# A change to a kernel

A Trainium2 kernel in Tile for eight cores. Each change is traced through the code before it is run; then its result is given, and at the end why.

## The inputs

From the reference program:

~~~python
D_MODEL = 2048
BATCH = 1
SEQ = 256
DEPTH = 1
CTX_LEN = 256
GRID_W = 64
Q_BLOCK = 128
ROPE_THETA = 10000.0
EPS = 1e-6
ADA_CHUNKS = 6
A_HEADS = 16
A_KV_HEADS = 4
A_HEAD_DIM = 128
B_HEADS = 8
B_HEAD_DIM = 64
B_V_DIM = 2 * B_HEAD_DIM
A_Q = A_HEADS * A_HEAD_DIM
A_KV = A_KV_HEADS * A_HEAD_DIM
B_QK = B_HEADS * 2 * B_HEAD_DIM
B_V = B_HEADS * B_V_DIM
KV_WIDTH = 2 * A_KV + B_QK + B_V
IN_WIDTH = KV_WIDTH + A_Q + B_QK + 2 * D_MODEL
D_FF = -(-8 * D_MODEL // (3 * 256)) * 256
kernel_name = "hybrid_gqa_diffattn_prefix_dit_block"
_drawn_inputs = setup_float32
def setup_float32(seed: int = 0) -> dict:
    key = jax.random.key(0)
    ks = jax.random.split(key, 24)
    f32 = jnp.float32
    L = DEPTH
    def w(k, shape, fan_in, s=1.0):
        return jax.random.normal(k, shape, f32) * (s * fan_in ** -0.5)
    def gain(k, shape):
        return 1.0 + 0.05 * jax.random.normal(k, shape, f32)
    return {
        'x': jax.random.normal(ks[0], (BATCH, SEQ, D_MODEL), f32),
        'c': jax.random.normal(ks[1], (BATCH, D_MODEL), f32),
        'ctx': jax.random.normal(ks[2], (BATCH, CTX_LEN, D_MODEL), f32),
        'c_ctx': jax.random.normal(ks[3], (D_MODEL,), f32),
        'w_ada': w(ks[4], (L, D_MODEL, ADA_CHUNKS * D_MODEL), D_MODEL, 0.5),
        'b_ada': 0.02 * jax.random.normal(ks[5], (L, ADA_CHUNKS * D_MODEL), f32),
        'norm1_g': gain(ks[6], (L, D_MODEL)),
        'w_in': w(ks[7], (L, D_MODEL, IN_WIDTH), D_MODEL),
        'q_norm_a': gain(ks[8], (L, A_HEAD_DIM)),
        'k_norm_a': gain(ks[9], (L, A_HEAD_DIM)),
        'q_norm_b': gain(ks[10], (L, B_HEAD_DIM)),
        'k_norm_b': gain(ks[11], (L, B_HEAD_DIM)),
        'lam_q1': 0.1 * jax.random.normal(ks[12], (L, B_HEAD_DIM), f32),
        'lam_k1': 0.1 * jax.random.normal(ks[13], (L, B_HEAD_DIM), f32),
        'lam_q2': 0.1 * jax.random.normal(ks[14], (L, B_HEAD_DIM), f32),
        'lam_k2': 0.1 * jax.random.normal(ks[15], (L, B_HEAD_DIM), f32),
        'subln_g': gain(ks[16], (L, B_V_DIM)),
        'w_br_a': w(ks[17], (L, A_Q, D_MODEL), A_Q),
        'w_br_b': w(ks[18], (L, B_V, D_MODEL), B_V),
        'w_out': w(ks[19], (L, D_MODEL, D_MODEL), D_MODEL),
        'norm2_g': gain(ks[20], (L, D_MODEL)),
        'w_ff_gate': w(ks[21], (L, D_MODEL, D_FF), D_MODEL),
        'w_ff_up': w(ks[22], (L, D_MODEL, D_FF), D_MODEL),
        'w_ff_down': w(ks[23], (L, D_FF, D_MODEL), D_FF),
    }
def setup_float32(seed=0):
    import zlib
    import numpy as np
    out = dict(_drawn_inputs(seed))
    spreads = {}
    factors = {'norm1_g': 8.0,
     'q_norm_a': 8.0,
     'k_norm_a': 8.0,
     'q_norm_b': 8.0,
     'k_norm_b': 8.0,
     'lam_q1': 8.0,
     'lam_k1': 4.166,
     'lam_q2': 64.0,
     'lam_k2': 8.0,
     'subln_g': 7.505,
     'norm2_g': 3.681}
    for name, (base, spread) in spreads.items():
        noise = np.random.default_rng([zlib.crc32(name.encode()), seed]).standard_normal(out[name].shape)
        drawn = base * np.exp(spread * noise) if base else spread * noise
        out[name] = __import__('jax').numpy.asarray(drawn.astype(out[name].dtype))
    for name, factor in factors.items():
        out[name] = (out[name] * factor).astype(out[name].dtype)
    return out
def setup_inputs():
    return {k: jnp.asarray(v).astype(jnp.bfloat16) for k, v in setup_float32(0).items()}
~~~

## The kernel

This version passes the check below. Parts that the changes do not touch are left out, as marked.

~~~python
import math
import numpy as np
import ml_dtypes
import concourse.bass as bass
from concourse import mybir
BF = mybir.dt.bfloat16
F32 = mybir.dt.float32
F16 = mybir.dt.float16
AF = mybir.ActivationFunctionType
ALU = mybir.AluOpType
AX = mybir.AxisListType
C8 = ("core_a", "core_b", "hbm")
EPS = 1e-6
GROUPS = [list(range(8))]
LIMIT = 4
def input_shard_spec():
    return {
# ... lines 18 to 23 left out
        "w_ff_down": (None, C8, None),
    }
def _rope_tables():
    def ang(hd):
        nf = hd // 4
        freqs = (10000.0 ** (-np.arange(nf, dtype=np.float32) / nf)).astype(np.float32)
        row = np.repeat(np.arange(4, dtype=np.float32), 64)
        col = np.tile(np.arange(64, dtype=np.float32), 4)
        return np.concatenate([row[:, None] * freqs, col[:, None] * freqs], axis=-1)
    a, b = ang(128), ang(64)
    t = np.concatenate([np.cos(a), np.sin(a), np.cos(b), np.sin(b)], axis=-1).astype(np.float32)
    return np.ascontiguousarray(t.reshape(2, 128, 192).transpose(1, 0, 2))
def kernel(tc, ins, outs):
    nc = tc.nc
    V, A, P, T, S = nc.vector, nc.scalar, nc.gpsimd, nc.tensor, nc.sync
    SYNC = mybir.DependencyInfo(mybir.DependencyClass.Sync, mybir.DependencyReason.DATA)
    NOSYNC = mybir.DependencyInfo(mybir.DependencyClass.NoSync, mybir.DependencyReason.DATA)
    hist = []
    def wd(dst, src):
        d = S.dma_start(out=dst, in_=src)
        if len(hist) >= 8:
            tc.add_manual_dep(d.ins, hist[-LIMIT].ins.name, SYNC, reason="bound the loads in flight")
        hist.append(d)
        return d
# ... lines 48 to 53 stand in the diff
         tc.sbuf_pool(name="tmp", bufs=2) as tmp, \
         tc.psum_pool(name="ps", bufs=4) as psp, \
         tc.psum_pool(name="pp", bufs=4) as ppp:
        def bank(name="pb"):
            return psp.tile([128, 512], F32, tag="b", name=name)
        def bankp(name="pp"):
            return ppp.tile([128, 512], F32, tag="p", name=name)
        def bankb(name="pbb"):
            return psp.tile([128, 1024], BF, tag="b", name=name)
        def bankbp(name="ppb"):
            return ppp.tile([128, 1024], BF, tag="p", name=name)
        def bankh(name="pbh"):
            return psp.tile([128, 1024], F16, tag="b", name=name)
# ... lines 67 to 74 stand in the diff
        hT = hbuf[:, 0:4096].bitcast(F16).rearrange("p (k n) -> p k n", k=16)
# ... lines 76 to 85 stand in the diff
                send(*a, **k)(block_collective=block)
            sv = cst.tile([128, 128], BF, name="sv")
            tgb = cst.tile([128, 1024], F32, name="tgb")
            xc = tgb[:, 0:512].bitcast(BF).rearrange("p (i d) -> p i d", i=2)
            xcn = tgb[:, 512:1024].bitcast(F16).rearrange("p (i d) -> p i d", i=2)
            tg = tgb[:].rearrange("p (a j n) -> p a j n", a=2, j=2)
            sq2 = cst.tile([128, 2, 256], F32, name="sq2")
            sqb = cst.tile([128, 2, 256], BF, name="sqb")
            onec = cst.tile([128, 1], BF, name="onec")
            xst = sq2[:].rearrange("p j n -> p (j n)").bitcast(F16).rearrange("p (i k n) -> p i k n", i=2, k=16)
            scr = cst.tile([128, 2, 384], F32, name="scr")
            act = scr[:].rearrange("p t n -> p (t n)").bitcast(BF).rearrange("p (k n) -> p k n", k=6)
            TA = cst.tile([128, 2, 2, 2, 128], F32, name="TA")
            wl = TA[:].rearrange("p a b c d -> p (a b c d)").bitcast(BF).rearrange("p (k g c) -> p k g c", k=16, g=2)
            ident = cst.tile([128, 128], BF, name="ident")
# ... lines 101 to 103 left out
            ones = cst.tile([128, 128], F32, name="ones")
            rope = scr[:].rearrange("p t n -> p (t n)")[:, 0:384].rearrange("p (t n) -> p t n", t=2)
            gv = cst.tile([1, 768], BF, name="gv")
            gq = cst.tile([128, 384], F32, name="gq")
            sg = cst.tile([128, 128], F32, name="sg")
            onesb = cst.tile([1, 128], BF, name="onesb")
# ... lines 110 to 114 left out
            m1 = cst.tile([128, 2, 2, 2], F32, name="m1")
            xo = cst.tile([128, 2, 256], BF, name="xo")
            def warm(n, bk=bankp):
                pw_ = bk("warm")
                for _ in range(n):
                    T.matmul(pw_[:], identh[:], xst[:].rearrange("p i k n -> p (i k n)")[:, 0:512], start=True, stop=True)
            pid = S.partition_id()
            S.dma_start(out=xc[:, 0, :], in_=ins["x"][0, bass.ds(pid * 32, 32), :].rearrange("n (q d) -> (n q) d", q=4))
            bav = ins["b_ada"][0].rearrange("(c r j q) -> c r j q", c=6, r=8, j=2)
            wada = ins["w_ada"][0].rearrange("(k p) c -> p k c", p=128)
            def load_ada(ch, step=4):
                w = slot()[:, 0:4096].rearrange("p (k c) -> p k c", k=16)
                for k in range(0, 16, step):
                    wd(w[:, k:k + step, :], wada[:, k:k + step, bass.ds(pid * 256 + 2048 * ch, 256)])
                return w
            wa = {0: load_ada(0)}
            for j in range(2):
                S.dma_start(out=sv[50 + 6 * j:56 + 6 * j, :], in_=bav[:, bass.ds(pid, 1), j, :].rearrange("c r q -> (c r) q"))
            S.dma_start(out=sv[48:50, :], in_=ins["norm2_g"][0].rearrange("(r j q) -> r j q", r=8, j=2)[bass.ds(pid, 1), :, :].rearrange("r j q -> (r j) q"))
            wa[1] = load_ada(1)
            m1_done = []
            def ada_mv(w, ch, out2):
                for j in range(2):
                    pm = bank("pm")
                    for k in range(16):
                        T.matmul(pm[:, 0:2], w[:, k, 128 * j:128 * j + 128], sc[:, k, :], start=(k == 0), stop=(k == 15))
                    e_ = V.tensor_scalar(out=out2[j], in0=pm[:, 0:2], scalar1=svT[:, 50 + 6 * j + ch:51 + 6 * j + ch], scalar2=None, op0=ALU.add)
                    m1_done.append(e_)
# ... lines 143 to 146 left out
            def coff(base, kind):
                if kind == "q":
                    return pid * 256 + base
                if kind == "h":
                    return (pid >> 1) * 128 + base
                return pid * 128 + base
            wB, wA = {}, {}
            def load_wi(segs, dst, width, parts, kk):
                ds = []
                for k0, n in parts:
                    w = slot()[:, 0:n * width].rearrange("p (k c) -> p k c", k=n)
                    for a in range(0, n, kk):
                        m = min(kk, n - a)
                        for o, w_, base, kind in segs:
                            ds.append(wd(w[:, a:a + m, o:o + w_], win[:, k0 + a:k0 + a + m, bass.ds(coff(base, kind), w_)]))
                    for k in range(n):
                        dst[k0 + k] = w[:, k, :]
                return ds
            EN = mybir.EngineType
            with tc.manual_schedule(engines={EN.PE, EN.DVE, EN.Activation, EN.Pool, EN.SP}):
                V.memset(mhalf[:], -0.5)
                V.memset(ones[:], 1.0)
                V.memset(onesb[:], 1.0)
                V.memset(onec[:], 1.0)
                A.dma_start(out=sv[0:16, :], in_=ins["c"][0].rearrange("(k p) -> k p", p=128))
                A.dma_start(out=sv[16:32, :], in_=ins["c_ctx"][:].rearrange("(k p) -> k p", p=128))
                A.dma_start(out=ident[:], in_=ident_d[:])
                A.dma_start(out=xc[:, 1, :], in_=ins["ctx"][0].rearrange("n (q d) -> (n q) d", q=4))
# ... lines 175 to 177 left out
                P.dma_start(out=sv[32:48, :], in_=ins["norm1_g"][0].rearrange("(k p) -> k p", p=128))
                for nm, o, w_ in (('q_norm_a', 0, 128), ('k_norm_a', 128, 128), ('q_norm_b', 256, 64), ('k_norm_b', 320, 64), ('subln_g', 384, 128), ('lam_q1', 512, 64), ('lam_k1', 576, 64)):
                    P.dma_start(out=gv[:, o:o + w_], in_=ins[nm][:, :])
                pv = bankb()
                T.transpose(pv[:, 0:32], sv[0:32, :], ident[0:32, 0:32])
                V.tensor_copy(svT[:, 0:32], pv[:, 0:32])
                A.activation(th[:], svT[:, 0:32], AF.Tanh, scale=0.5)
                ssq = cst.tile([128, 2], F32, name="ssq")
                jk = hbuf[:, 0:1024].bitcast(F32)
                jk2 = hbuf[:, 1024:2048].bitcast(F32)
                V.scalar_tensor_tensor(out=jk[:, 0:512], in0=xc[:, 0, :], scalar=1.0, in1=xc[:, 0, :], op0=ALU.mult, op1=ALU.mult, accum_out=ssq[:, 0:1])
                A.activation(jk2[:, 0:512], xc[:, 1, :], AF.Square, accum_out=ssq[:, 1:2])
                V.tensor_scalar(out=th[:], in0=th[:], scalar1=0.5, scalar2=0.5, op0=ALU.mult, op1=ALU.add)
                V.tensor_tensor(out=sc[:].rearrange("p k c -> p c k"), in0=th[:].rearrange("p (c k) -> p c k", c=2),
                                in1=svT[:, 0:32].rearrange("p (c k) -> p c k", c=2), op=ALU.mult)
                psq = bank("psq")
                T.matmul(psq[:, 0:2], grp[:], ssq[:], start=True, stop=True)
                rsx = cst.tile([128, 2], F32, name="rsx")
                V.tensor_scalar(out=rsx[:], in0=psq[:, 0:2], scalar1=1.0 / 2048, scalar2=EPS, op0=ALU.mult, op1=ALU.add)
                P.tensor_tensor(out=rsx[:], in0=rsx[:], in1=mhalf[:, 0:2], op=ALU.pow)
                V.tensor_scalar(out=xcn[:, 0, :], in0=xc[:, 0, :], scalar1=rsx[:, 0:1], scalar2=None, op0=ALU.mult)
                A.activation(xcn[:, 1, :], xc[:, 1, :], AF.Copy, scale=rsx[:, 1:2])
                for i in range(2):
                    pt = bankh()
                    for c in range(4):
# ... lines 203 to 209 stand in the diff
                        T.transpose(pv2[:, 0:62], sv[0:62, :], ident[0:62, 0:62])
# ... lines 211 to 217 stand in the diff
                S.dma_start(out=rope, in_=rope_d[:])
# ... lines 219 to 226 stand in the diff
                                       in1=n1g.rearrange("p (r j) -> p r j", r=8).unsqueeze(3).to_broadcast([128, 8, 2, 2]),
                                       op0=ALU.add, op1=ALU.mult)
                def modulate(hdst, src, cond):
                    for k in range(16):
                        r, j = k // 2, k % 2
                        sca, shi = A1[:, r, j, cond:cond + 1], g1[:, r, 0, j, cond:cond + 1]
                        dst, s_ = hdst[:, k, :].rearrange("p (r n) -> p r n", r=8), src[:, :, k, :]
                        if k % 3 != 2:
                            V.tensor_scalar(out=dst, in0=s_, scalar1=sca, scalar2=shi, op0=ALU.mult, op1=ALU.add)
                        else:
                            A.activation(dst, s_, AF.Identity, bias=shi, scale=sca)
                modulate(hT, xg, 0)
            load_wi(SEGA, wA, 512, ((0, 8), (8, 8)), 4)
            wgt = [slot()[:, 0:4096].rearrange("p (k c) -> p k c", k=16) for _ in range(2)]
# ... lines 241 to 246 stand in the diff
                for k in range(0, nk, step):
                    wd(w[:, k:k + step, :], src[0].rearrange("(k p) c -> p k c", p=128)[:, k:k + step, :])
                return w
            wbb = wload(ins["w_br_b"], 8, 4)
            wba = wload(ins["w_br_a"], 16, 4)
            for ch in (2, 3, 4):
                wa[ch] = load_ada(ch)
            wot = wload(ins["w_out"], 16, 4)
            qk = cst.tile([128, 2, 5, 128], F16, name="qk")
            kc = cst.tile([128, 2, 2, 128], F16, name="kc")
            vv = cst.tile([128, 4, 2, 128], BF, name="vv")
# ... lines 258 to 260 left out
            oT = cst.tile([128, 3, 256], BF, name="oT")
            def f_tile(n, name):
                return tmp.tile([128, 384], F32, tag="f", bufs=7, name=name)[:, 0:n]
            def sums(parts, n, width, mid=None):
                sj = tmp.tile([128, 384], F32, tag="sj", bufs=2, name="sj")[:, 0:n * width]
                A.activation(sj, parts, AF.Square, scale=width ** -0.5)
                ms = tmp.tile([128, 4], F32, tag="ms", bufs=4, name="ms")
                V.reduce_sum(ms[:, 0:n], sj.rearrange("p (n w) -> p n w", n=n), axis=AX.X)
                V.tensor_scalar(out=ms[:, 0:n], in0=ms[:, 0:n], scalar1=EPS, scalar2=None, op0=ALU.add)
                rr = tmp.tile([128, 4], F32, tag="rr", bufs=6, name="rr")
                if mid is not None:
                    mid()
                P.tensor_tensor(out=rr[:, 0:n], in0=ms[:, 0:n], in1=mhalf[:, 0:n], op=ALU.pow)
                return rr
# ... lines 275 to 281 stand in the diff
                for rt in range(2):
                    pA.append(bank("pa"))
                for rt, ks in ((0, range(0, 8)), (1, range(0, 8)), (0, range(8, 16)), (1, range(8, 16))):
                    for k in ks:
                        T.matmul(pA[rt][:], hT[:, k, 128 * rt:128 * rt + 128], wA[k][:, 0:512], start=(k == 0), stop=(k == 15))
                        yield 0.263
                for kv in range(2):
                    pb = bankp("pca")
                    pCA.append(pb)
                    for rt in range(2):
                        for k in range(16):
                            T.matmul(pb[:, 128 * rt:128 * rt + 128], hcT[:, k, 128 * rt:128 * rt + 128],
                                     wA[k][:, 256 + 128 * kv:384 + 128 * kv], start=(k == 0), stop=(k == 15))
                            yield 0.066
                def gate(ab, j, after=None):
                    pg = bankp("pg")
                    for k in range(16):
                        T.matmul(pg[:, 0:256], wgt[ab][:, k, 128 * j:128 * j + 128], hT[:, k, :], start=(k == 0), stop=(k == 15))
                        if k < 15:
                            yield 0.131
                    A.activation(tg[:, ab, j, :], pg[:, 0:256], AF.Tanh, scale=0.5)
# ... lines 303 to 307 left out
                def matvec(n):
                    for _ in range(n):
                        if not mvs:
                            return
                        ch, j, k = mvs.pop(0)
                        if not pm:
                            pm.append(bankp("pm"))
                        o = 4 * ch + 2 * j
                        T.matmul(pm[0][:, o:o + 2], wa[ch][:, k, 128 * j:128 * j + 128], sc[:, k, :], start=(k == 0), stop=(k == 15))
# ... lines 317 to 320 left out
                for ch in range(2, 5):
                    V.tensor_tensor(out=ad[:, ch - 2, :, :], in0=pm[0][:, 4 * ch:4 * ch + 4].rearrange("p (j c) -> p j c", j=2),
                                    in1=svT[:, 50 + ch:57 + ch:6].unsqueeze(2).to_broadcast([128, 2, 2]), op=ALU.add)
                V.tensor_scalar(out=gm[:], in0=ad[:, 0, :, 0], scalar1=0.5, scalar2=None, op0=ALU.mult)
                V.scalar_tensor_tensor(out=A2[:], in0=ad[:, 2, :, 0], scalar=1.0, in1=svT[:, 48:50], op0=ALU.add, op1=ALU.mult)
                V.tensor_copy(xso[1][:, :, 128], ad[:, 1, :, 0])
# ... lines 327 to 339 left out
            class Attn:
# ... lines 341 to 371 left out
                def copy(self, i, eng):
                    st = tmp.tile([128, 512], BF, tag="st", bufs=4, name="st")
                    (V.tensor_copy if eng is V else A.copy)(st[:], self.pt[i][:, 0:512])
                    self.st[i] = st
# ... lines 376 to 408 left out
            with tc.manual_schedule(engines={EN.PE, EN.DVE, EN.Activation, EN.Pool}):
# ... lines 410 to 543 left out
                def diff(g):
# ... lines 545 to 547 left out
                    o0 = tmp.tile([128, 128], F32, tag="o0", name="o0")
# ... lines 549 to 564 left out
                ds = []
# ... lines 566 to 602 left out
                wait_o = send(bufO[:], oT[:, 2, :])
# ... lines 604 to 613 left out
                A.copy(qT[:, 0:2, :].rearrange("p a b -> p (a b)"), pka[:, 512:1024])
                fill(0.9)
                for rt in range(2):
                    T.transpose(pka[:, rt * 128:rt * 128 + 128], kc[:, rt, 0, :], identh[:])
                V.tensor_copy(kT[:, 0, :], pka[:, 0:512])
                A.copy(vv[:, 0:2, 0, :], pCA[1][:, 0:256].rearrange("p (r d) -> p r d", r=2))
                fill(0.6)
                wait_o(block_collective=True)
                B = Attn([(qt, hd, None) for qt in range(2) for hd in range(2)], 0, bank, bankb)
                def heads(qt):
                    poa = bankb("poa")
                    oas = []
                    for hd in range(2):
                        oa = tmp.tile([128, 128], BF, tag="oa", bufs=4, name="oa")
                        if hd == 0:
                            V.tensor_scalar(out=oa[:], in0=B.po[2 * qt + hd][:, 0:128], scalar1=B.rc[2 * qt + hd][:], scalar2=None, op0=ALU.mult)
                        else:
                            A.activation(oa[:], B.po[2 * qt + hd][:, 0:128], AF.Copy, scale=B.rc[2 * qt + hd][:])
                        oas.append(oa)
                    fill(0.3)
                    for hd in range(2):
                        T.transpose(poa[:, 128 * hd:128 * hd + 128], oas[hd][:], ident[:])
                    V.tensor_copy(oT[:, qt, :], poa[:, 0:256])
                    bcast(bufA[:, 2048 * qt:2048 * qt + 2048].rearrange("p (r b) -> p r b", r=8), oT[:, qt, :])
# ... lines 638 to 642 left out
                B.copy(0, V)
                fill(0.4)
                B.trans(1)
                B.copy(1, V)
# ... lines 647 to 655 left out
                B.copy(2, V)
                fill(0.3)
                B.trans(3)
                B.copy(3, A)
                B.recip(2)
                B.recip(3)
                B.out(2)
                fill(0.5)
                B.out(3)
                heads(1)
                fill_to(10000)
                mg = cst.tile([128, 2, 2, 128], BF, name="mg")
# ... lines 668 to 674 stand in the diff
                    for j in range(2):
                        for r in range(8):
                            T.matmul(pbb[:, 128 * j:128 * j + 128], wbb[:, r, 128 * j:128 * j + 128], bufO[:, r, 128 * t:128 * t + 128], start=(r == 0), stop=(r == 7))
                    mb = f_tile(256, "mb")
                    V.scalar_tensor_tensor(out=mb.rearrange("p (j n) -> p j n", j=2), in0=tg[:, 1, :, 128 * t:128 * t + 128], scalar=1.0,
                                           in1=pbb[:, 0:256].rearrange("p (j n) -> p j n", j=2), op0=ALU.add, op1=ALU.mult)
                    pba = bank("pba")
                    for j in range(2):
                        for r in range(8):
                            for hd in range(2):
                                T.matmul(pba[:, 128 * j:128 * j + 128], wba[:, 2 * r + hd, 128 * j:128 * j + 128], bA[:, t, r, hd, :],
                                         start=(r == 0 and hd == 0), stop=(r == 7 and hd == 1))
                    ma = f_tile(256, "ma")
                    V.scalar_tensor_tensor(out=ma.rearrange("p (j n) -> p j n", j=2), in0=tg[:, 0, :, 128 * t:128 * t + 128], scalar=1.0,
                                           in1=pba[:, 0:256].rearrange("p (j n) -> p j n", j=2), op0=ALU.add, op1=ALU.mult)
                    V.tensor_tensor(out=mg[:, t, :, :].rearrange("p j n -> p (j n)"), in0=ma, in1=mb, op=ALU.add)
                    bcast(bufB[:, t, :, :], mg[:, t, :, :].rearrange("p j n -> p (j n)"))
                    sent4.append(cc.last_trigger)
                sent5 = []
                def out_proj(t):
                    pw = bankp("pw")
                    for j in range(2):
                        for jj in range(2):
                            for r in range(8):
                                T.matmul(pw[:, 128 * j:128 * j + 128], wot[:, 2 * r + jj, 128 * j:128 * j + 128], bB[:, t, r, jj, :],
                                         start=(jj == 0 and r == 0), stop=(jj == 1 and r == 7))
                    xs = xso[t]
                    for j in range(2):
# ... lines 703 to 710 stand in the diff
                pxo = bankb("pxo")
                for j in range(2):
                    for t in range(2):
                        T.transpose(pxo[:, 256 * j + 128 * t:256 * j + 128 * t + 128], xo[:, t, 128 * j:128 * j + 128], ident[:])
                V.tensor_copy(xoT[:].rearrange("p a b -> p (a b)"), pxo[:, 0:512])
                out_proj(0)
                out_proj(1)
            identf = cst.tile([128, 128], F32, name="identf")
            P.tensor_copy(identf[:], ident[:])
# ... lines 720 to 735 stand in the diff
                return rs2
            def make_rB(rs2):
                prs = bank("prs")
                for t in range(2):
                    V.tensor_scalar(out=drs[:, t, :], in0=identf[:], scalar1=rs2[:, t:t + 1], scalar2=None, op0=ALU.mult)
                    T.matmul(prs[:, 128 * t:128 * t + 128], ones[:], drs[:, t, :], start=True, stop=True)
                rBc.append(V.tensor_copy(rB[:], prs[:, 0:256]))
            fg = ins["w_ff_gate"][0].rearrange("(k p) c -> p k c", p=128)
            fu = ins["w_ff_up"][0].rearrange("(k p) c -> p k c", p=128)
            wg0, wg1 = {}, {}
            for k0 in range(0, 16, 4):
                w = slot()[:, 0:3072].rearrange("p (k g c) -> p k g c", k=4, g=2)
                for a in range(0, 4, 2):
                    for gu, f_ in enumerate((fg, fu)):
                        wd(w[:, a:a + 2, gu, :], f_[:, k0 + a:k0 + a + 2, 0:384])
                for k in range(4):
                    wg0[k0 + k] = w[:, k, :, :]
            for d in hist[-4:]:
                tc.add_manual_dep(d.ins, sent4[1].ins.name, SYNC, reason="the exchange of the merged rows goes ahead of the loads")
            n0 = len(hist)
            last_cols = []
            for k0 in range(0, 16, 6):
                n = min(6, 16 - k0)
                w = slot()[:, 0:640 * n].rearrange("p (k g c) -> p k g c", k=n, g=2)
                for a in range(0, n, 2):
                    for gu, f_ in enumerate((fg, fu)):
                        wd(w[:, a:a + 2, gu, :], f_[:, k0 + a:k0 + a + 2, 384:704])
                last_cols.append((k0, n, w))
                for k in range(n):
                    wg1[k0 + k] = w[:, k, :, :]
            for d in hist[n0:n0 + 4]:
                tc.add_manual_dep(d.ins, sent5[0].ins.name, SYNC, reason="the exchange of the rows goes ahead of the loads")
            V.memset(act[64:128, 5, :], 0.0)
            def ff_mm(fts, hooks={}):
                pg = {f: [(bank if f in (2, 5) else bankp)("pgu") for _ in range(2 if f < 5 else 1)] for f in fts}
                if len(fts) == 3:
                    for k in range(16):
                        for f in fts:
                            for gu, pb in enumerate(pg[f]):
                                T.matmul(pb[:, 0:128], wg0[k][:, gu, 128 * f:128 * f + 128], bx[0][:, k // 2, k % 2, :], start=(k == 0), stop=(k == 15))
                        if (0, k) in hooks:
                            hooks[0, k]()
                for t in range(len(fts) == 3, 2):
                    for f in fts:
                        for gu, pb in enumerate(pg[f]):
                            for k in range(16):
                                lh = wg0[k][:, gu, 128 * f:128 * f + 128] if f < 3 else wg1[k][:, gu, 128 * f - 384:128 * f - 256] if f < 5 else wl[:, k, :, :].rearrange("p a b -> p (a b)")
                                T.matmul(pb[:, 128 * t:256 + t - 128 * (1 - t)], lh, bx[t][:, k // 2, k % 2, :], start=(k == 0), stop=(k == 15))
                        if (t, f) in hooks:
                            hooks[t, f]()
                return pg
            def ff_ev(pg):
                for f, pb in pg.items():
                    n = 128 if f < 5 else 64
                    pgt = pb[0][0:n]
                    pup = pb[1] if f < 5 else pb[0][64:128]
                    rb = rB[:] if f < 5 else rB[64:128]
                    bs = tmp.tile([128, 2], F32, tag="bs", bufs=4, name="bs")
                    for i, b_ in enumerate((pgt, pup)):
                        c_ = V.tensor_copy(bs[0:n, i:i + 1], b_[:, 256:257])
                        tc.add_manual_dep(c_.ins, rBc[0].ins.name, NOSYNC, reason="the row scales come first")
                    bg, bu = bs[0:n, 0:1], bs[0:n, 1:2]
                    ta = f_tile(256, "ta")
                    tu = f_tile(256, "tu")
                    V.tensor_tensor(out=ta[0:n], in0=pgt[:, 0:256], in1=rB[0:n], op=ALU.mult)
                    V.tensor_tensor(out=tu[0:n], in0=pup[:, 0:256], in1=rb, op=ALU.mult)
                    sl = f_tile(256, "sl")
                    A.activation(sl[0:n], ta[0:n], AF.Silu, bias=bg)
                    ev = V.scalar_tensor_tensor(out=act[0:n, f, :], in0=tu[0:n], scalar=bu, in1=sl[0:n], op0=ALU.add, op1=ALU.mult)
                    evs.append(ev)
# ... lines 806 to 812 stand in the diff
                    c_ = V.tensor_copy(wl[:, k0:k0 + n, :, :], w[:, :, :, 256:320])
# ... lines 814 to 870 stand in the diff
~~~

## The check

Each version is built for the chip and then run in the instruction-level simulator with its race detector on. The run must end, and the outputs must be finite and agree with the reference within bounds. A version can fail by a data race, a semaphore race, a deadlock, NaN or inf, wrong values, a read of memory that it has not written, or a refusal by the build. The simulator fills memory that was never written with NaN and refuses most reads of bytes that still belong to an earlier tile. Tile gives a tile its slot at its first write; tiles of one tag take their slots in the order in which the code first writes them, while other ready work may be reordered; a deadlock over slots is found when the kernel is built.

## Change 1, to the kernel above

~~~diff
--- before.py
+++ after.py
@@ -48,6 +48,7 @@
     ident_d = nc.inline_tensor(np.eye(128, dtype=np.float32).astype(ml_dtypes.bfloat16), "ident_const")
     identh_d = nc.inline_tensor(np.eye(128, dtype=np.float16), "identh_const")
     grp_d = nc.inline_tensor(np.kron(np.eye(32, dtype=np.float32), np.ones((4, 4), dtype=np.float32)), "grp_const")
+    own_d = nc.inline_tensor(np.repeat(np.eye(8, dtype=np.float32)[:, None, :], 128, axis=1), "own_const")
     rope_d = nc.inline_tensor(_rope_tables(), "rope_const")
     with tc.sbuf_pool(name="cst", bufs=1) as cst, \
          tc.sbuf_pool(name="ring", bufs=12) as ring, \
@@ -67,8 +68,8 @@
         def slot():
             return ring.tile([128, 4224], BF, tag="w", name="w")
         g1 = cst.tile([128, 8, 2, 2, 2], F32, name="g1")
-        gss = cst.tile([128, 8, 2], F32, name="gss")
-        bufA = cst.tile([128, 4112], BF, name="bufA")
+        gg = cst.tile([128, 8, 2], F32, name="gg")
+        bufA = cst.tile([128, 4144], BF, name="bufA")
         bufO = cst.tile([128, 8, 256], BF, name="bufO")
         bufB = cst.tile([128, 2, 8, 256], BF, name="bufB")
         hbuf = cst.tile([128, 8192], BF, name="hbuf")
@@ -76,10 +77,10 @@
         hcT = hbuf[:, 4096:8192].bitcast(F16).rearrange("p (k n) -> p k n", k=16)
         cg = bufA[:, 0:4096].bitcast(F16).rearrange("p (r k n) -> p r k n", r=8, k=16)
         xg = bufB[:].rearrange("p j r n -> p (j r n)").bitcast(F16).rearrange("p (r k n) -> p r k n", r=8, k=16)
-        with tc.collective(replica_groups=GROUPS, shared_outs=[g1[:], gss[:], bufA[:], bufB[:], bufO[:]], sems=16) as cc:
+        with tc.collective(replica_groups=GROUPS, shared_outs=[g1[:], gg[:], bufA[:], bufB[:], bufO[:]], sems=16) as cc:
             sem = list(cc.sems)
-            def send(dst, src, pat="R p f -> S p R f", form="repeat"):
-                s = sem.pop(0)
+            def send(dst, src, pat="R p f -> S p R f", form="repeat", s=None):
+                s = sem.pop(0) if s is None else s
                 inc = cc.remote_dma_broadcast_einops(dst, src, remote_sem=s, **{form: pat})
                 return lambda **k: cc.wait_inc(s, inc, acquire=[dst], **k)
             def bcast(*a, block=False, **k):
@@ -203,7 +204,9 @@
                         T.transpose(pt[:, 128 * c:128 * c + 128], xcn[:, i, 128 * c:128 * c + 128], identh[:])
                     V.tensor_copy(xst[:, i, :, :].rearrange("p (q c) n -> p c n q", q=4), pt[:, 0:512].rearrange("p (c n q) -> p c n q", c=4, q=4))
                     if i == 0:
-                        wait_x = send(xg.rearrange("p r k n -> p r (k n)"), xst[:, 0, :, :].rearrange("p k n -> p (k n)"))
+                        s0 = sem.pop(0)
+                        inc0 = cc.remote_dma_broadcast_einops(xg.rearrange("p r k n -> p r (k n)"), xst[:, 0, :, :].rearrange("p k n -> p (k n)"),
+                                                              remote_sem=s0, repeat="R p f -> S p R f")
                         for nm, o, w_ in (('lam_q2', 640, 64), ('lam_k2', 704, 64)):
                             P.dma_start(out=gv[:, o:o + w_], in_=ins[nm][:, :])
                         pv2 = bankb()
@@ -211,7 +214,8 @@
                         V.tensor_copy(svT[:, 32:62], pv2[:, 32:62])
                 for ch in range(2):
                     ada_mv(wa[ch], ch, [m1[:, ch, j, :] for j in range(2)])
-                wait_1 = send(g1[:].rearrange("p r a b c -> p r (a b c)"), m1[:].rearrange("p a b c -> p (a b c)"))
+                inc0 += cc.remote_dma_broadcast_einops(g1[:].rearrange("p r a b c -> p r (a b c)"), m1[:].rearrange("p a b c -> p (a b c)"),
+                                                       remote_sem=s0, repeat="R p f -> S p R f")
                 warm(10)
                 dB = load_wi(SEGB, wB, 384, ((0, 8),), 4)
                 load_wi(SEGB, wB, 384, ((8, 4),), 4)
@@ -219,8 +223,7 @@
                 load_wi(SEGB, wB, 384, ((12, 4),), 4)
                 for d in dB[:4]:
                     tc.add_manual_dep(d.ins, m1_done[-1].ins.name, SYNC, reason="the first exchanges go ahead of the loads")
-                wait_x()
-                wait_1()
+                cc.wait_inc(s0, inc0, acquire=[g1[:], bufB[:]])
                 wait_c = send(cg.rearrange("p r k n -> p r (k n)"), xst[:, 1, :, :].rearrange("p k n -> p (k n)"))
                 tc.add_manual_dep(cc.last_trigger.ins, dB[3].ins.name, SYNC, reason="the first loads go ahead of the exchange of ctx")
                 V.scalar_tensor_tensor(out=A1[:], in0=g1[:, :, 1, :, :], scalar=1.0,
@@ -241,6 +244,8 @@
             for ab in (1, 0):
                 for k in range(0, 16, 4):
                     wd(wgt[ab][:, k:k + 4, :], win[:, k:k + 4, bass.ds(pid * 256 + GT[ab], 256)])
+            own = cst.tile([128, 8], F32, name="own")
+            S.dma_start(out=own[:], in_=own_d[:].rearrange("a p r -> p a r")[:, bass.ds(pid, 1), :].rearrange("p a r -> p (a r)"))
             wd(xo[:], ins["x"][0].rearrange("(t p) c -> p t c", p=128)[:, :, bass.ds(pid * 256, 256)])
             def wload(src, nk, step):
                 w = slot()[:, 0:256 * nk].rearrange("p (k c) -> p k c", k=nk)
@@ -275,7 +280,9 @@
             ad = cst.tile([128, 4, 2, 2], F32, name="ad")
             gm = cst.tile([128, 2], F32, name="gm")
             A2 = cst.tile([128, 2], F32, name="A2")
-            xso = [cst.tile([128, 2, 128 + t], BF, name=f"xso{t}") for t in range(2)]
+            xso0 = cst.tile([128, 256], BF, name="xso0")
+            xso1 = cst.tile([128, 262], BF, name="xso1")
+            xso = [xso0[:].rearrange("p (j c) -> p j c", j=2), xso1[:, 0:258].rearrange("p (j c) -> p j c", j=2)]
             xoT = cst.tile([128, 2, 256], BF, name="xoT")
             pA, pCA, pbb, mbs = [], [], [], []
             def steps():
@@ -668,7 +675,7 @@
                 xn_ = cst.tile([128, 2, 2, 128], BF, name="xnew")
                 bA = bufA[:, 0:4096].rearrange("p (t r h n) -> p t r h n", t=2, r=8, h=2)
                 bB = bufB[:].rearrange("p t r (j n) -> p t r j n", j=2)
-                bx = [bufA[:, 0:2048].rearrange("p (r j c) -> p r j c", r=8, j=2), bufA[:, 2048:4112].rearrange("p (r j c) -> p r j c", r=8, j=2)]
+                bx = [bufA[:, 0:2048].rearrange("p (r j c) -> p r j c", r=8, j=2), bufA[:, 2048:4144].rearrange("p (r c) -> p r c", r=8)[:, :, 0:258].rearrange("p r (j c) -> p r j c", j=2)]
                 sent4 = []
                 def merge(t):
                     pbb = bankp("pbb")
@@ -703,8 +710,9 @@
                         V.scalar_tensor_tensor(out=xn_[:, t, j, :], in0=pw[:, 128 * j:128 * j + 128], scalar=gm[:, j:j + 1], in1=xoT[:, j, 128 * t:128 * t + 128],
                                                op0=ALU.mult, op1=ALU.add)
                         A.activation(xs[:, j, 0:128], xn_[:, t, j, :], AF.Copy, scale=A2[:, j:j + 1])
-                    bcast(bx[t].rearrange("p r j c -> p r (j c)"), xs[:].rearrange("p j c -> p (j c)"))
-                    sent5.append(cc.last_trigger)
+                    if t == 0:
+                        bcast(bx[0].rearrange("p r j c -> p r (j c)"), xso0[:])
+                        sent5.append(cc.last_trigger)
                     A.activation(sqb[:, :, 128 * t:128 * t + 128], xn_[:, t, :, :], AF.Square, scale=2048 ** -0.5)
                 merge(0)
                 merge(1)
@@ -720,16 +728,16 @@
             drs = cst.tile([128, 2, 128], F32, name="drs")
             rB = cst.tile([128, 256], F32, name="rB")
             rBc = []
+            e5 = bufA[:, 2048:4144].rearrange("p (r c) -> p r c", r=8)
             def row_sums():
                 pss = bank("pss")
                 for t in range(2):
                     for j in range(2):
                         T.matmul(pss[:, t:t + 1], sqb[:, j, 128 * t:128 * t + 128], onec[:], start=(j == 0), stop=(j == 1))
-                ssl = cst.tile([128, 2], F32, name="ssl")
-                V.tensor_copy(ssl[:], pss[:, 0:2])
-                bcast(gss[:], ssl[:])
+                V.tensor_copy(xso1[:, 258:262].bitcast(F32), pss[:, 0:2])
+                bcast(e5, xso1[:])
                 ss2 = cst.tile([128, 2], F32, name="ss2")
-                V.reduce_sum(ss2[:], gss[:].rearrange("p r t -> p t r"), axis=AX.X)
+                V.reduce_sum(ss2[:], e5[:, :, 258:262].bitcast(F32).rearrange("p r t -> p t r"), axis=AX.X)
                 V.tensor_scalar(out=ss2[:], in0=ss2[:], scalar1=EPS, scalar2=None, op0=ALU.add)
                 rs2 = cst.tile([128, 2], F32, name="rs2")
                 P.tensor_tensor(out=rs2[:], in0=ss2[:], in1=mhalf[:, 0:2], op=ALU.pow)
@@ -806,7 +814,7 @@
             evs = []
             rs2 = []
             with tc.manual_schedule(engines={EN.PE}):
-                pg = ff_mm((0, 1, 2), hooks={(0, 9): lambda: rs2.append(row_sums()), (1, 0): lambda: make_rB(rs2[0])})
+                pg = ff_mm((0, 1, 2), hooks={(0, 2): lambda: rs2.append(row_sums()), (1, 0): lambda: make_rB(rs2[0])})
             ff_ev(pg)
             for i, (k0, n, w) in enumerate(last_cols):
                 if i % 2:
@@ -814,57 +822,77 @@
                 else:
                     c_ = A.copy(wl[:, k0:k0 + n, :, :], w[:, :, :, 256:320])
                 tc.add_manual_dep(c_.ins, evs[-1].ins.name, NOSYNC, reason="the earlier columns come first")
-            for f in (3, 4, 5):
-                ff_ev(ff_mm((f,)))
             wa[5] = load_ada(5)
-            ada_mv(wa[5], 5, [ad[:, 3, j, :] for j in range(2)])
-            gB = cst.tile([128, 256], F32, name="gB")
-            xnat = cst.tile([128, 2, 256], BF, name="xnat")
-            pgB = bank("pgB")
-            for j in range(2):
-                dgt = tmp.tile([128, 128], F32, tag="o0", name="dgt")
-                V.tensor_scalar(out=dgt[:], in0=identf[:], scalar1=ad[:, 3, j, 0:1], scalar2=None, op0=ALU.mult)
-                T.matmul(pgB[:, 128 * j:128 * j + 128], ones[:], dgt[:], start=True, stop=True)
-            V.tensor_copy(gB[:], pgB[:, 0:256])
-            pxn = bankb("pxn")
-            for t in range(2):
-                for j in range(2):
-                    T.transpose(pxn[:, 256 * t + 128 * j:256 * t + 128 * j + 128], xn_[:, t, j, :], ident[:])
-            V.tensor_copy(xnat[:].rearrange("p a b -> p (a b)"), pxn[:, 0:512])
+            xm = slot()[:, 0:4096].rearrange("p (t r j n) -> p t r j n", t=2, r=8, j=2)
+            with tc.manual_schedule(engines={EN.PE}):
+                for f in (3, 4, 5):
+                    ff_ev(ff_mm((f,)))
+                    if f == 3:
+                        ada_mv(wa[5], 5, [ad[:, 3, j, :] for j in range(2)])
+                        gl = cst.tile([128, 2], F32, name="gl")
+                        V.tensor_copy(gl[:], ad[:, 3, :, 0])
+                        bcast(gg[:], gl[:])
+                        for t in range(2):
+                            for r in range(8):
+                                A.activation(xm[:, t, r, :, :], xn_[:, t, :, :], AF.Copy, scale=own[:, r:r + 1])
             wdn = []
             for g in range(3):
-                w = slot()[:, 0:4096].rearrange("p (k c) -> p k c", k=2)
-                for kk in range(2):
-                    k = 2 * g + kk
-                    for h in range(2):
-                        cs_ = slice(1024 * h, 1024 * h + 1024)
-                        if k < 5:
-                            wd(w[:, kk, cs_], ins["w_ff_down"][0, 128 * k:128 * k + 128, cs_])
-                        else:
-                            wd(w[0:64, kk, cs_], ins["w_ff_down"][0, 640:704, cs_])
-                            wd(w[64:128, kk, cs_], ins["w_ff_down"][0, 576:640, cs_])
-                wdn.append(w)
-            pT = hbuf[:, 4096:8192].rearrange("p (t s n) -> p t s n", t=2, s=8)
-            fin = cst.tile([128, 2, 256], BF, name="fin")
-            bo = bufA[:, 0:4096].rearrange("p (t r b) -> p t r b", t=2, r=8)
-            for t in range(2):
-                for c in range(4):
-                    pd = (bank if c % 2 else bankp)("pd")
-                    for k in range(6):
-                        T.matmul(pd[:], act[:, k, 128 * t:128 * t + 128], wdn[k // 2][:, k % 2, 512 * c:512 * c + 512], start=(k == 0), stop=(k == 5))
-                    o = pT[:, t, 2 * c:2 * c + 2, :].rearrange("p s n -> p (s n)")
-                    V.tensor_copy(o[:, 0:256], pd[:, 0:256])
-                    A.copy(o[:, 256:512], pd[:, 256:512])
-                bcast(bufB[:, t, :, :], pT[:, t, :, :], pat="R p S f -> S p R f", form="rearrange")
-            for t in range(2):
-                pf = bank("pf")
-                for r in range(8):
-                    T.matmul(pf[:, 0:256], ident[:], bufB[:, t, r, :], start=(r == 0), stop=(r == 7))
-                fs = f_tile(256, "fs")
-                V.tensor_tensor(out=fs[:], in0=pf[:, 0:256], in1=gB[:], op=ALU.mult)
-                fin_op = V.tensor_tensor(out=fin[:, t, :], in0=fs[:], in1=xnat[:, t, :], op=ALU.add)
-                bcast(bo[:, t, :, :], fin[:, t, :])
-            for t in range(2):
-                d = S.dma_start(out=outs[0][0, 128 * t:128 * t + 128, :].rearrange("p (r b) -> p r b", r=8), in_=bo[:, t, :, :])
-                if t == 0:
-                    tc.add_manual_dep(d.ins, fin_op.ins.name, SYNC, reason="the last exchange goes first")
+                wdn.append(slot()[:, 0:4096].rearrange("p (k c) -> p k c", k=2))
+            for h in range(2):
+                cs_ = slice(1024 * h, 1024 * h + 1024)
+                for k in range(6):
+                    w = wdn[k // 2][:, k % 2, cs_]
+                    if k < 5:
+                        wd(w, ins["w_ff_down"][0, 128 * k:128 * k + 128, cs_])
+                    else:
+                        wd(w[0:64], ins["w_ff_down"][0, 640:704, cs_])
+                        wd(w[64:128], ins["w_ff_down"][0, 576:640, cs_])
+            pT = hbuf[:, 4096:8192].rearrange("p (t h s n) -> p t h s n", t=2, h=2, s=8)
+            bi = bufB[:].rearrange("p t r n -> p (t r n)").rearrange("p (t h r n) -> p t h r n", t=2, h=2, r=8)
+            bo = bufA[:, 0:4096].rearrange("p (t h r n) -> p t h r n", t=2, h=2, r=8)
+            fin = cst.tile([128, 2, 2, 128], BF, name="fin")
+            fin_op = []
+            xmc = xm.rearrange("p t r j n -> p t (r j) n")
+            ggc = gg[:].rearrange("p r j -> p (r j)")
+            def down(t, h, groups):
+                s0 = 0
+                for i, n in enumerate(groups):
+                    pd = (bank if i % 2 else bankp)("pd")
+                    for c in range(s0, s0 + n):
+                        for k in range(6):
+                            T.matmul(pd[:, 128 * (c - s0):128 * (c - s0) + 128], wdn[k // 2][:, k % 2, 1024 * h + 128 * c:1024 * h + 128 * c + 128],
+                                     act[:, k, 128 * t:128 * t + 128], start=(k == 0), stop=(k == 5))
+                    for c in range(s0, s0 + n):
+                        V.scalar_tensor_tensor(out=pT[:, t, h, c, :], in0=pd[:, 128 * (c - s0):128 * (c - s0) + 128], scalar=ggc[:, 8 * h + c:8 * h + c + 1],
+                                               in1=xmc[:, t, 8 * h + c, :], op0=ALU.mult, op1=ALU.add)
+                    s0 += n
+            def scatter(t, hs):
+                s_, inc = sem.pop(0), 0
+                for h in hs:
+                    inc += cc.remote_dma_broadcast_einops(bi[:, t, h, :, :], pT[:, t, h, :, :], remote_sem=s_, rearrange="R p S f -> S p R f")
+                return lambda: cc.wait_inc(s_, inc, acquire=[bufB[:]], block_collective=False)
+            def gather(t, hs, wait):
+                wait()
+                s_, inc = sem.pop(0), 0
+                for h in hs:
+                    pf = bank("pf")
+                    for r in range(8):
+                        T.matmul(pf[:, 0:128], bi[:, t, h, r, :], ident[:], start=(r == 0), stop=(r == 7))
+                    fin_op.append(V.tensor_copy(fin[:, t, h, :], pf[:, 0:128]))
+                    inc += cc.remote_dma_broadcast_einops(bo[:, t, h, :, :], fin[:, t, h, :], remote_sem=s_, repeat="R p f -> S p R f")
+                cc.wait_inc(s_, inc, acquire=[bufA[:]], block_collective=False)
+            with tc.manual_schedule(engines={EN.PE}):
+                for h in range(2):
+                    down(0, h, (4, 4))
+                w0 = scatter(0, (0, 1))
+                down(1, 0, (4, 4))
+                w1 = scatter(1, (0,))
+                down(1, 1, (2, 2, 2, 1, 1))
+                w2 = scatter(1, (1,))
+                gather(0, (0, 1), w0)
+                gather(1, (0,), w1)
+                gather(1, (1,), w2)
+            d0 = S.dma_start(out=outs[0][0, 0:128, :], in_=bo[:, 0, :, :, :].rearrange("p h r n -> p (h r n)"))
+            tc.add_manual_dep(d0.ins, fin_op[-1].ins.name, SYNC, reason="the last exchange goes first")
+            for h in range(2):
+                S.dma_start(out=outs[0][0, 128:256, 1024 * h:1024 * h + 1024], in_=bo[:, 1, h, :, :].rearrange("p r n -> p (r n)"))
~~~

### Trace

1. The hunks in order.
- `own_d`: constant of shape 8x128x8.
- `gss` becomes `gg`; `bufA` widens from 4112 to 4144 columns; `shared_outs` follows; `send` may be given a semaphore.
- The broadcasts of x and of `m1` share `s0`, with one wait.
- `own` [128,8] is loaded on the sync queue.
- `xso` becomes views of `xso0` (256) and `xso1` (262).
- `bx[1]` is restrided to 262 per core; `out_proj` broadcasts only `bx[0]`.
- `row_sums` puts its fp32 sums into `xso1[:, 258:262]` and broadcasts `e5`; its hook moves from (0,9) to (0,2).
- The tail is rewritten: `xm` in the ring, `gl`/`gg`, transposed down products, three scatters, three gathers, new output DMAs.

2. Semaphores: does `sems=16` suffice? Pops: s0, `wait_c`, `bufO`, two of `heads`, two of `merge`, `bx[0]`, `e5`, `gg`, three scatters, three gathers: 1+1+1+2+2+1+1+1+3+3 = 16. The old version used 15. The printed pops fit exactly; the left-out lines show none, and no printed name points to another exchange.

3. Can one `s0` be met by the wrong increments? The only wait is `cc.wait_inc(s0, inc0, acquire=[g1[:], bufB[:]])`, for the sum of both increments. The Trainium skill (DMA) warns about an intermediate wait on a semaphore shared by two DMAs in flight; here there is none, since the total cannot be reached before both have landed from every core. The scatter of t=0 and the gather of t=0 add up two increments each and also wait only for the total. No partial wait exists.

4. `xso1`: is every byte written before the send? As (j c) with c=129, columns 0-127 and 129-256 come from the `A.activation` into `xs[:, j, 0:128]`, columns 128 and 257 from `V.tensor_copy(xso[1][:, :, 128], ...)`, and 258-261 from the copy in `row_sums`. All 262 are written. Column 258 is byte 516, a multiple of 4, so the fp32 view starts aligned. In `bufA` the view starts at element 2048+262r+258, always even, and the row step 262 is 131 fp32 words. 2048+8*262 = 4144, the tile's width.

5. A question over `e5`: the low halves of fp32 sums travel as bf16 and may look like bf16 NaN. The broadcast does no arithmetic, and the reader is `e5[:, :, 258:262].bitcast(F32)`; the matmuls read only `[:, :, 0:258]`. The bytes are harmless unless the simulator checks a DMA's values by dtype, which no printed line shows. A small risk remains, also for `bitcast` on a strided view whose last dim is contiguous.

6. Does `e5` overwrite something still read? It covers `bA[:, 1]`, which `merge(1)` reads on every core. A core sends `e5` after its `out_proj(1)`, which needs every core's `bufB[:, 1]`, sent after that core's `merge(1)` matmuls. Ordered by data. `bx[0]` against `merge(0)` is ordered alike.

7. The (0,2) hook: PE runs in manual order and waits for `sqb`, written by ScalarE from `xn_`, after both `out_proj` calls. Nothing there depends on later PE work. Tag "b": f=2 holds two, `pss` is the third, `prs` the fourth of four. Tag "p" holds four for f=0 and 1. `ff_mm((3,))` takes "p" banks after `ff_ev` of f=0, whose inputs need `rB`, made earlier at (1,0). `pm` for `ada_mv` can take the slots of `pss` and `prs`, both read by then. No cycle.

8. Ring, 12 slots: `wa` 0,1 (2), `wB` 3 (5), `wA` 2 (7), `wgt` 2 (9), `wbb`, `wba` (11), `wa` 2-4 (14), `wot` (15), `wg0` 4 (19), `wg1` 3 (22), `wa5` (23), `xm` (24), `wdn` 3 (27). Live together at the end: `wg0` 4, `wg1` 3, `wa5`, `xm`, `wdn` 3 = 12. Tiles 23-27 take the five slots that `wg0` and `wg1` do not hold, left by tiles up to 15, all consumed by `out_proj(1)`. First writes run `wa5`, `xm`, `wdn`, as in the code; `xm` is first written by ScalarE from `xn_` and `own`, neither of which needs `wdn`. No slot cycle.

9. `own[p, r]` = eye[pid, r]: the rearranged slice takes plane pid, partition step 8, eight contiguous values. So `xm[:, t, r, j, :]` equals `xn_[:, t, j, :]` for r = pid and zero elsewhere.

10. Arithmetic of `down`. Output partition = column in block c, free = token: lhsT is `wdn[...][:, k%2, 1024h+128c : +128]`, rhs `act[:, k, 128t:...]`. For h=0, c=0 the chain k=0..5 ends before c=1 starts in the same bank; a `start` there clears the bank's bits but not its data (Trainium skill, PSUM), and group 0 is complete. Last group: h=1, groups (2,2,2,1,1) sum to 8. The gate is `ggc[:, 8h+c]`: `gg[p, r, j]` flattens to 2r+j, and core r owns columns 256r+128j, that is 128(2r+j) = 1024h+128c. `xmc` has the same index. The residual is thus added once over the eight cores. k=5: `act[64:128, 5]` is memset to zero and the weight rows there are finite.

11. Operands: `scalar_tensor_tensor` has one PSUM input, a [128,1] fp32 scalar and a bf16 SBUF input, legal for VectorE. The `gather` matmul uses bf16 `bi` and bf16 `ident`, N=128, into fp32.

12. Scatter: block S of `pT[:, t, h]` goes to core S at `bi[:, t, h, R, :]`. Summing r with `ident` as moving operand gives bi.T: tokens by 128 columns 1024h+128S. `fin[:, t, h]` is broadcast to `bo[:, t, h, r, :]`; flattened (h r n) it is 1024h+128r+n, the output column. The last stores use the same index for t=1.

13. Cross-core reuse. A scatter into `bufB` must follow every core's `out_proj` reads: the sender has received `e5` from all, sent after those reads. Its t=1 writes land in other bytes than the t=0 ones being read. A gather into `bufA` must follow every core's `bx` and `e5` reads: it needs scatter t=0 from every core, sent after `act` is complete for all f, with the row scales taken from `e5`. `gg` is received once and has no earlier user. `pT` reuses `hcT`'s half of `hbuf`, whose reads ended in attention.

14. Can the deferred waits `w0`, `w1`, `w2` hang? All three scatters are triggered before any of them. Gather t=0 then waits only on work already sent by every core, then triggers and waits on a broadcast symmetric on all cores. `block_collective=False` is passed on each. No circular need.

15. Removed block: `gB`, `xnat`, `dgt`, `pgB`, `pxn` have no remaining reader; `sent5[1]` is not read in the printed lines. On-chip space shrinks: two 1 KiB and 512 B class tiles leave, while `own`, `gl` and 64 bytes of `bufA` come.

16. Weighing: no certain fault is found. The riskiest new access is the fp32 pair inside the bf16 `e5` message, closed by the exact width 4144, the even offsets and the last-dim view of 258:262. What remains is builder treatment of that strided view, and the semaphore count that fits with nothing spare. The forecast is a pass.

Verdict before the run: it passes the check (chance of passing: 77 in 100).

### Result

The version produced NaN or inf.

~~~text
concourse.bass_interp.WorkerFailure: Worker process crashed during simulation: 3 (exit code 1), 5 (exit code 1), 6 (exit code 1)
Worker 3 raised bass_rust.NonfiniteError: xso1_397 has 1 nan elements, 0.0029818702290076333%
(The other workers' errors are in this exception's `raised`, and on stderr.)
~~~

## Trying a fix

Step 5 named this risk. One NaN in `xso1` is 1 of 128*262 = 33536 elements, the printed 0.00298%: likely a low half in 258:262, sent as bf16. The sums need finite bf16 pieces, a rounded part and a remainder, whatever dtype a check uses.

~~~diff
--- before.py
+++ after.py
@@ -735,8 +735,11 @@
                     for j in range(2):
                         T.matmul(pss[:, t:t + 1], sqb[:, j, 128 * t:128 * t + 128], onec[:], start=(j == 0), stop=(j == 1))
-                V.tensor_copy(xso1[:, 258:262].bitcast(F32), pss[:, 0:2])
+                V.tensor_copy(xso1[:, 258:260], pss[:, 0:2])
+                V.scalar_tensor_tensor(out=xso1[:, 260:262], in0=xso1[:, 258:260], scalar=-1.0, in1=pss[:, 0:2], op0=ALU.mult, op1=ALU.add)
                 bcast(e5, xso1[:])
                 ss2 = cst.tile([128, 2], F32, name="ss2")
-                V.reduce_sum(ss2[:], e5[:, :, 258:262].bitcast(F32).rearrange("p r t -> p t r"), axis=AX.X)
+                ss4 = cst.tile([128, 4], F32, name="ss4")
+                V.reduce_sum(ss4[:], e5[:, :, 258:262].rearrange("p r c -> p c r"), axis=AX.X)
+                V.tensor_tensor(out=ss2[:], in0=ss4[:, 0:2], in1=ss4[:, 2:4], op=ALU.add)
                 V.tensor_scalar(out=ss2[:], in0=ss2[:], scalar1=EPS, scalar2=None, op0=ALU.add)
                 rs2 = cst.tile([128, 2], F32, name="rs2")
~~~

Columns 258:262 now hold two rounded sums and two remainders, all finite bf16, and the message keeps its width and its single semaphore. The receiver adds the pieces in fp32, so about 16 bits of each sum survive, ample for a row scale. One tile of four fp32 values is new. The main risk is a fault in the new tail, which the crash came before: its scatters, its gathers or its transposed product. Chance of passing: 83 in 100.

The patched version passed the check.

The run confirms that with rounded sums and remainders in columns 258:262 the check meets no NaN, and that the tail passes too; the patched version was not run on a chip. The patch removes the NaN patterns that the check refuses by changing the data sent; it mends nothing that a chip would have got wrong. It gives up the exact fp32 sums, keeping about 16 bits, and adds two small VectorE operations. "The sums need finite bf16 pieces" is too strong: the run shows only that such pieces suffice.

## Why change 1 failed

The deciding rule is that the simulator tests the values that a pure copy such as this broadcast reads, in the dtype they are accessed as. It follows from the message, whose share counts the whole tile in bf16 elements; of the accesses that put the sums in the tile and send them, only `bcast(e5, xso1[:])` covers the whole tile in that dtype. The passing run agrees with it but, since it also removes the fp32 write, does not separate the two accesses.

The upper half of a finite fp32 whose exponent and leading bits are kept is a finite bf16. The lower half is arbitrary mantissa bits: with the eight bits in the exponent place all ones and the seven below not all zero, it reads as NaN. Before the change `ssl` and `gss` were F32 tiles, so `bcast(gss[:], ssl[:])` read the sums as the values they are.

On a chip only the checker objects: the broadcast moves bytes between equal dtypes, and the matmuls read only `[:, :, 0:258]`.

The trace in hindsight. Step 5 had the fault in hand but wrote "The bytes are harmless unless the simulator checks a DMA's values by dtype, which no printed line shows" and left "a small risk". That set a question aside on the absence of a rule, although the check lists NaN or inf among the failures. A core sends 128 x 2 = 256 lower halves; against a chance near 1 in 256 for each, some of eight cores would almost surely hold such a pattern. Step 16 then treated alignment and width as closing that access; they say nothing about how the values read.

Step 14 speaks of the gathers waiting. `cc.wait_inc` with `block_collective=False` itself holds no engine; later accesses to the acquired buffers wait. Its conclusion of no circular wait stands.

Step 15 miscounts space: `gB` and `xnat` free 1 KiB each per partition, but `dgt` shared tag `o0`, which stays. It also omits 8 bytes of growth in `xso1` (258 to 262 columns; `xso0` keeps its 256) and the 8 bytes that `ssl` gives up. The patched version adds 16 bytes per partition for `ss4`.

To carry over. When a change packs fp32 words into a bf16 tile and sends the tile, check the dtype of the sending operand: lower halves read as bf16 can be NaN patterns, and this simulator refuses them even in a pure copy.
